# Rework of the expert phase: a tighter item bound, more item widths, later initial loads and clear, and a new place for narrow items' look-ahead row transposes

A Trainium2 kernel in raw Bass, reviewed for correctness before it was run.

## The reference

~~~python
import math
import jax, jax.numpy as jnp
from jax import lax
import numpy as np
D_MODEL = 1024
BATCH = 1
SEQ = 1024
DEPTH = 1
N_MIXERS = 2
N_ATTN_LAYERS = (DEPTH + N_MIXERS - 1) // N_MIXERS
N_CONV_LAYERS = DEPTH // N_MIXERS
HEAD_DIM = 64
N_Q_HEADS = D_MODEL // HEAD_DIM
N_KV_HEADS = 4
GQA_GROUP = N_Q_HEADS // N_KV_HEADS
WINDOW = 128
Q_DIM = N_Q_HEADS * HEAD_DIM
KV_DIM = N_KV_HEADS * HEAD_DIM
QKV_DIM = Q_DIM + 2 * KV_DIM
NUM_BUCKETS = 32
MAX_EXACT = NUM_BUCKETS // 2
MAX_DISTANCE = 128
CONV_CHANNELS = D_MODEL
CONV_WIDTH = 31
N_EXPERTS = 32
TOP_K = 4
D_EXPERT = D_MODEL
SWIGLU_LIMIT = 7.0
SWIGLU_ALPHA = 1.702
EXPERT_BLOCK = 128
NORM_EPS = 1e-5
NEG_INF = -1e30
kernel_name = "hybrid_swa_conformer_moe_adaln"
def _rmsnorm(x, g):
    xf = x.astype(jnp.float32)
    y = xf * lax.rsqrt(jnp.mean(xf * xf, axis=-1, keepdims=True) + NORM_EPS)
    return (y * g.astype(jnp.float32)).astype(x.dtype)
def _layernorm(x, g, b):
    xf = x.astype(jnp.float32)
    mu = jnp.mean(xf, axis=-1, keepdims=True)
    var = jnp.mean(jnp.square(xf - mu), axis=-1, keepdims=True)
    y = (xf - mu) * lax.rsqrt(var + NORM_EPS)
    return (y * g.astype(jnp.float32) + b.astype(jnp.float32)).astype(x.dtype)
def _band_geometry():
    dist = jnp.arange(WINDOW)[:, None] + WINDOW - jnp.arange(2 * WINDOW)[None, :]
    n = jnp.maximum(dist, 0)
    nf = jnp.maximum(n, 1).astype(jnp.float32)
    large = MAX_EXACT + (jnp.log(nf / MAX_EXACT) / math.log(MAX_DISTANCE / MAX_EXACT)
                         * (NUM_BUCKETS - MAX_EXACT)).astype(jnp.int32)
    large = jnp.minimum(large, NUM_BUCKETS - 1)
    bucket = jnp.where(n < MAX_EXACT, n, large)
    return dist, bucket
def _rel_bias(table):
    _, bucket = _band_geometry()
    bias = table[bucket]
    return jnp.transpose(bias, (2, 0, 1)).reshape(N_KV_HEADS, GQA_GROUP, WINDOW, 2 * WINDOW)
def _sliding_window_attention(h, w_qkv, b_qkv, w_o, b_o, sinks, rel_bias):
    bsz, seq, _ = h.shape
    nb = seq // WINDOW
    qkv = h @ w_qkv + b_qkv
    q, k, v = jnp.split(qkv, [Q_DIM, Q_DIM + KV_DIM], axis=-1)
    q = q.reshape(bsz, nb, WINDOW, N_KV_HEADS, GQA_GROUP, HEAD_DIM) * (HEAD_DIM ** -0.5)
    k = k.reshape(bsz, nb, WINDOW, N_KV_HEADS, HEAD_DIM)
    v = v.reshape(bsz, nb, WINDOW, N_KV_HEADS, HEAD_DIM)
    pad = ((0, 0), (1, 0), (0, 0), (0, 0), (0, 0))
    kw = jnp.concatenate([jnp.pad(k, pad)[:, :-1], k], axis=2)
    vw = jnp.concatenate([jnp.pad(v, pad)[:, :-1], v], axis=2)
    scores = jnp.einsum('bnqhgd,bnshd->bnhgqs', q, kw).astype(jnp.float32)
    scores = scores + rel_bias.astype(jnp.float32)[None, None]
    dist, _ = _band_geometry()
    in_window = (dist >= 0) & (dist < WINDOW)
    key_pos = jnp.arange(nb)[:, None] * WINDOW + jnp.arange(2 * WINDOW)[None, :] - WINDOW
    valid = in_window[None] & (key_pos >= 0)[:, None, :]
    scores = jnp.where(valid[None, :, None, None], scores, NEG_INF)
    sink = sinks.astype(jnp.float32).reshape(N_KV_HEADS, GQA_GROUP)[None, None, :, :, None, None]
    sink = jnp.broadcast_to(sink, scores.shape[:-1] + (1,))
    probs = jax.nn.softmax(jnp.concatenate([scores, sink], axis=-1), axis=-1)[..., :-1]
    out = jnp.einsum('bnhgqs,bnshd->bnqhgd', probs.astype(vw.dtype), vw)
    return out.reshape(bsz, seq, Q_DIM) @ w_o + b_o
def _conformer_conv(h, w_in, b_in, w_dw, b_dw, ln_g, ln_b, w_out, b_out):
    u = h @ w_in + b_in
    a, g = jnp.split(u, 2, axis=-1)
    u = a * jax.nn.sigmoid(g)
    y = lax.conv_general_dilated(u, w_dw[:, None, :], window_strides=(1,),
                                 padding=[(CONV_WIDTH - 1, 0)],
                                 dimension_numbers=('NWC', 'WIO', 'NWC'),
                                 feature_group_count=CONV_CHANNELS) + b_dw
    y = jax.nn.silu(_layernorm(y, ln_g, ln_b))
    return y @ w_out + b_out
def _clamped_swiglu(u):
    glu, lin = jnp.split(u, 2, axis=-1)
    glu = jnp.minimum(glu, SWIGLU_LIMIT)
    lin = jnp.clip(lin, -SWIGLU_LIMIT, SWIGLU_LIMIT)
    return glu * jax.nn.sigmoid(SWIGLU_ALPHA * glu) * (lin + 1.0)
def _moe(h, w_r, b_r, w_in, b_in, w_out, b_out):
    bsz, seq, d = h.shape
    n_tok = bsz * seq
    n_slot = n_tok * TOP_K
    hf = h.reshape(n_tok, d)
    logits = hf @ w_r + b_r
    top_val, top_idx = lax.top_k(logits, TOP_K)
    gates = jax.nn.softmax(top_val.astype(jnp.float32), axis=-1).astype(h.dtype)
    flat_e = top_idx.reshape(-1)
    flat_t = jnp.repeat(jnp.arange(n_tok, dtype=jnp.int32), TOP_K)
    flat_g = gates.reshape(-1)
    order = jnp.argsort(flat_e)
    se = flat_e[order]
    counts = jnp.bincount(flat_e, length=N_EXPERTS)
    padded = (counts + EXPERT_BLOCK - 1) // EXPERT_BLOCK * EXPERT_BLOCK
    ustart = jnp.cumsum(counts) - counts
    pend = jnp.cumsum(padded)
    pstart = pend - padded
    dest = pstart[se] + jnp.arange(n_slot) - ustart[se]
    n_pad = n_slot + N_EXPERTS * EXPERT_BLOCK
    n_blk = n_pad // EXPERT_BLOCK
    tok_pad = jnp.zeros((n_pad,), jnp.int32).at[dest].set(flat_t[order])
    g_pad = jnp.zeros((n_pad,), h.dtype).at[dest].set(flat_g[order])
    blk_e = jnp.minimum(jnp.searchsorted(pend, jnp.arange(n_blk) * EXPERT_BLOCK, side='right'),
                        N_EXPERTS - 1)
    xs = hf[tok_pad].reshape(n_blk, EXPERT_BLOCK, d)
    def expert_block(args):
        xb, e = args
        u = xb @ w_in[e] + b_in[e]
        return _clamped_swiglu(u) @ w_out[e] + b_out[e]
    ys = lax.map(expert_block, (xs, blk_e)).reshape(n_pad, d)
    out = jnp.zeros((n_tok, d), h.dtype).at[tok_pad].add(ys * g_pad[:, None])
    return out.reshape(bsz, seq, d)
def setup_inputs(seed: int = 0) -> dict:
    key = jax.random.key(seed)
    ks = jax.random.split(key, 32)
    D, E, F = D_MODEL, N_EXPERTS, D_EXPERT
    nrm = lambda k, shape, s: jax.random.normal(k, shape, jnp.float32) * s
    return {
        "x": nrm(ks[0], (BATCH, SEQ, D), 1.0),
        "c": nrm(ks[1], (BATCH, D), 1.0),
        "w_mod": nrm(ks[2], (DEPTH, D, 6 * D), 0.5 * D ** -0.5),
        "b_mod": nrm(ks[3], (DEPTH, 6 * D), 0.02),
        "norm_mix_g": 1.0 + nrm(ks[4], (DEPTH, D), 0.02),
        "norm_ffn_g": 1.0 + nrm(ks[5], (DEPTH, D), 0.02),
        "attn_w_qkv": nrm(ks[6], (N_ATTN_LAYERS, D, QKV_DIM), D ** -0.5),
        "attn_b_qkv": nrm(ks[7], (N_ATTN_LAYERS, QKV_DIM), 0.02),
        "attn_w_o": nrm(ks[8], (N_ATTN_LAYERS, Q_DIM, D), Q_DIM ** -0.5),
        "attn_b_o": nrm(ks[9], (N_ATTN_LAYERS, D), 0.02),
        "attn_sinks": nrm(ks[10], (N_ATTN_LAYERS, N_Q_HEADS), 0.5),
        "rel_bias_table": nrm(ks[11], (NUM_BUCKETS, N_Q_HEADS), 0.5),
        "conv_w_in": nrm(ks[12], (N_CONV_LAYERS, D, 2 * CONV_CHANNELS), D ** -0.5),
        "conv_b_in": nrm(ks[13], (N_CONV_LAYERS, 2 * CONV_CHANNELS), 0.02),
        "conv_w_dw": nrm(ks[14], (N_CONV_LAYERS, CONV_WIDTH, CONV_CHANNELS), CONV_WIDTH ** -0.5),
        "conv_b_dw": nrm(ks[15], (N_CONV_LAYERS, CONV_CHANNELS), 0.02),
        "conv_ln_g": 1.0 + nrm(ks[16], (N_CONV_LAYERS, CONV_CHANNELS), 0.02),
        "conv_ln_b": nrm(ks[17], (N_CONV_LAYERS, CONV_CHANNELS), 0.02),
        "conv_w_out": nrm(ks[18], (N_CONV_LAYERS, CONV_CHANNELS, D), CONV_CHANNELS ** -0.5),
        "conv_b_out": nrm(ks[19], (N_CONV_LAYERS, D), 0.02),
        "router_w": nrm(ks[20], (DEPTH, D, E), D ** -0.5),
        "router_b": nrm(ks[21], (DEPTH, E), 0.01),
        "moe_w_in": nrm(ks[22], (DEPTH, E, D, 2 * F), D ** -0.5),
        "moe_b_in": nrm(ks[23], (DEPTH, E, 2 * F), 0.02),
        "moe_w_out": nrm(ks[24], (DEPTH, E, F, D), F ** -0.5),
        "moe_b_out": nrm(ks[25], (DEPTH, E, D), 0.02),
        "final_norm_g": 1.0 + nrm(ks[26], (D,), 0.02),
    }
def reference(x, c, w_mod, b_mod, norm_mix_g, norm_ffn_g, attn_w_qkv, attn_b_qkv, attn_w_o, attn_b_o,
              attn_sinks, rel_bias_table, conv_w_in, conv_b_in, conv_w_dw, conv_b_dw, conv_ln_g, conv_ln_b,
              conv_w_out, conv_b_out, router_w, router_b, moe_w_in, moe_b_in, moe_w_out, moe_b_out,
              final_norm_g):
    rel_bias = _rel_bias(rel_bias_table)
    c_act = jax.nn.silu(c)
    for i in range(DEPTH):
        mod = c_act @ w_mod[i] + b_mod[i]
        sh_m, sc_m, g_m, sh_f, sc_f, g_f = jnp.split(mod, 6, axis=-1)
        h = _rmsnorm(x, norm_mix_g[i]) * (1.0 + sc_m[:, None]) + sh_m[:, None]
        j = i // N_MIXERS
        if i % N_MIXERS == 0:
            m = _sliding_window_attention(h, attn_w_qkv[j], attn_b_qkv[j], attn_w_o[j], attn_b_o[j],
                                          attn_sinks[j], rel_bias)
        else:
            m = _conformer_conv(h, conv_w_in[j], conv_b_in[j], conv_w_dw[j], conv_b_dw[j],
                                conv_ln_g[j], conv_ln_b[j], conv_w_out[j], conv_b_out[j])
        x = x + g_m[:, None] * m
        h = _rmsnorm(x, norm_ffn_g[i]) * (1.0 + sc_f[:, None]) + sh_f[:, None]
        x = x + g_f[:, None] * _moe(h, router_w[i], router_b[i], moe_w_in[i], moe_b_in[i],
                                     moe_w_out[i], moe_b_out[i])
    return _rmsnorm(x, final_norm_g)
_drawn_inputs = setup_inputs
def setup_inputs(seed=0):
    import zlib
    import numpy as np
    out = dict(_drawn_inputs(seed))
    spreads = {}
    factors = {'norm_mix_g': 8.0,
     'norm_ffn_g': 3.404,
     'attn_b_qkv': 6.055,
     'attn_b_o': 5.728,
     'attn_sinks': 59.876,
     'router_b': 21.902,
     'moe_b_in': 8.0,
     'moe_b_out': 41.676,
     'final_norm_g': 7.717}
    for name, (base, spread) in spreads.items():
        noise = np.random.default_rng([zlib.crc32(name.encode()), seed]).standard_normal(out[name].shape)
        drawn = base * np.exp(spread * noise) if base else spread * noise
        out[name] = __import__('jax').numpy.asarray(drawn.astype(out[name].dtype))
    for name, factor in factors.items():
        out[name] = (out[name] * factor).astype(out[name].dtype)
    return out
~~~

## The kernel before

This version passed the check below.

Parts that the change does not touch are left out, as marked.

~~~python
import numpy as np
import concourse.bass as bass
from concourse import mybir
from contextlib import ExitStack
P = 128
D = 1024
SEQ = 1024
KT = D // P
TT = SEQ // P
HD = 64
NQ, NKV, GRP = 16, 4, 4
QKV = 1536
NBUCKET = 32
E = 32
TOPK = 4
F = 1024
EPS = 1e-5
NEG = -1e30
UNITS = TT * NKV
RROW = 3 * P
ITEM = 256
NITEM = SEQ * TOPK // ITEM + E
WIDTHS = (128, 136, 144, 160, 176, 192, 224, 256)
NARROW = sum(w <= P for w in WIDTHS)
PIECE = 4096
NPIECE = 6
FIELDS = 5
NYG = 4
MCOLS = 512
NMOD = 6 * D // MCOLS
V_BMOD, V_GMIX, V_GFFN, V_BQKV, V_BO, V_N = 0, 48, 56, 64, 76, 84
def by_width(eng, width, body, first=0, end=None):
    end = len(WIDTHS) if end is None else end
    if end - first == 1:
        body(first)
        return
    mid = (first + end) // 2
    with eng.If(width < mid):
        by_width(eng, width, body, first, mid)
    with eng.Else():
        by_width(eng, width, body, mid, end)
def program(nc, x, c, w_mod, vecs, w_qkv, w_o, sinks, rel_table, router_w, router_b,
# ... lines 43 to 46 left out
    ALU = mybir.AluOpType
    ACT = mybir.ActivationFunctionType
    AX = mybir.AxisListType
    ctx = ExitStack()
    with ctx:
        def sb(name, shape, dt=f32):
            return ctx.enter_context(nc.sbuf_tensor(name, shape, dt))
        def sem(name):
            return ctx.enter_context(nc.semaphore(name))
        bias_rows_d = nc.dram_tensor("bias_rows_d", [NQ, P, RROW], f32).ap()
        xn_d = nc.dram_tensor("xn_d", [SEQ, D], f32).ap()
        list_d = nc.dram_tensor("list_d", [E * SEQ, 1], u32).ap()
        items_d = nc.dram_tensor("items_d", [NITEM + 1, FIELDS], i32).ap()
        y_d = nc.dram_tensor("y_d", [SEQ * TOPK + ITEM, D], f32).ap()
        ring = sb("ring", [P, NPIECE * PIECE])
        xr = sb("xr", [P, TT, D])
        U = sb("U", [P, 18432])
# ... lines 64 to 79 left out
        gboB = ring[:, 5 * PIECE + 3072:6 * PIECE]
        onehot = gboB.rearrange("p (t j e) -> p t j e", t=TT, j=TOPK)
        stages = [U[:, 0:PIECE], U[:, PIECE:2 * PIECE], piece(5), piece(3)]
        stage_of = [0, 1, 2, 3, 0, 1, 2, 0, 1, 2, 0, 1]
# ... lines 84 to 99 left out
        yT = U[:, 2048:4096].rearrange("p (k n) -> p k n", k=KT)
        ysb = U[:, 8192:10240].rearrange("p (b n) -> p b n", b=2)
        gbuf = U[:, 10240:10752].rearrange("p (b n) -> p b n", b=2)
        lbuf = [U[:, 10752:11008], U[:, 11008:11264], U[:, 14080:14336]]
# ... lines 104 to 106 left out
        biasT = U[:, 13312:14080].rearrange("p (e n) -> p e n", e=E)
        ohpos = U[:, 15360:16384].rearrange("p (t j e) -> p t j e", t=TT, j=TOPK)
        brow = U[:, 16900:17668].rearrange("p (r n) -> p r n", r=6)
        meta = U[:, 18236:18236 + FIELDS]
        metai = U[:, 18250:18250 + FIELDS].bitcast(i32)
        items = U[0:1, 17668:17668 + FIELDS * (NITEM + 1)].bitcast(i32)
        nrow = items[:, 3:4]
        idx = U[:, 17914:17916].bitcast(u32)
# ... lines 115 to 168 left out
        ps = ctx.enter_context(nc.psum_tensor("ps", [P, 8 * 512], f32))
# ... lines 170 to 227 left out
        STEPS = o_start(TT - 1) + 10
# ... lines 229 to 231 left out
        w_out_v = moe_w_out.rearrange("e (k p) (q n) -> e q p k n", p=P, n=512)
        def load_pieces_of(eng, e, p):
            if p < 4:
                dst = piece(p).rearrange("p (k s n) -> p k s n", k=KT, s=2)
                for s in range(2):
                    last = eng.dma_start(dst[:, :, s, :], w_in_v[e, p, :, :, s, :] if isinstance(e, int)
                                         else w_in_v[bass.ds(e, 1), p, :, :, s, :].rearrange("o p k n -> (o p) k n"))
                    last.then_inc(s_wl[p], 16)
            else:
                dst = piece(p).rearrange("p (k n) -> p k n", k=KT)
                src = w_out_v[e, p - 4] if isinstance(e, int) else \
                    w_out_v[bass.ds(e, 1), p - 4].rearrange("o p k n -> (o p) k n")
                eng.dma_start(dst, src).then_inc(s_wl[p], 16)
        def y_parts(wide):
            return [(1, 0, 1), (1, 1, 1), (0, 0, 1), (0, 1, 1)] if wide else [(0, 0, 3), (0, 1, 1)]
        steps_to = [2, 4, 6, 8, 12, 16]
        block = ctx.enter_context(nc.Block())
        @block.sync
        def _(sp):
# ... lines 251 to 292 left out
                src = bass.AP(tensor=bias_rows_d.tensor, offset=h * P * RROW + P - 1, ap=[[RROW - 1, P], [1, 2 * P]])
                sp.dma_start(relT[:, place, :], src).then_inc(s_T, 16)
            wo_v = w_o.rearrange("(k p) n -> p k n", p=P)
            for z in range(2):
                sp.wait_ge(s_qkv, len(groups) + (z + 1) * KT)
                sp.dma_start(wo[:, :, z * 512:z * 512 + 512], wo_v[:, :, z * 512:z * 512 + 512]).then_inc(s_wo[z], 16)
            def store_normed(t):
                sp.wait_ge(s_xn2, t + 1)
                sp.dma_start(xn_d[t * P:(t + 1) * P, :], xn2[:, t % 2, :]).then_inc(s_xnd[t % 2], 16)
            for t in range(TT - 2):
                store_normed(t)
            sp.wait_ge(s_pv, UNITS)
            sp.wait_ge(s_sadd, UNITS)
            sp.dma_start(brow[:, :, :], moe_b.rearrange("(r p) n -> p r n", p=P)).then_inc(s_brow, 16)
            sp.dma_start(fgB, final_g.partition_broadcast(P)).then_inc(s_late, 16)
            store_normed(TT - 2)
            store_normed(TT - 1)
            sp.wait_ge(s_op, 2 * TT)
            for p in (0, 1, 3, 4):
                load_pieces_of(sp, 0, p)
            sp.wait_ge(s_meta, 1)
            sp.dma_start(items_d, metai[0:NITEM + 1, :]).then_inc(s_itd, 16)
            sp.wait_ge(s_itd, 16)
            sp.dma_start(items, items_d.rearrange("(o i) n -> o (i n)", o=1)).then_inc(s_row, 16)
            sp.wait_ge(s_g, 32)
            load_pieces_of(sp, 0, 2)
            sp.wait_ge(s_yd, 1)
            load_pieces_of(sp, 0, 5)
            sp.wait_ge(s_row, 16)
            n_items = sp.value_load(nrow, min_val=1, max_val=NITEM)
            with sp.Fori(1, NITEM) as i:
                with sp.If(i < n_items):
                    e = sp.value_load(items[:, bass.ds(i * FIELDS, 1)], min_val=0, max_val=E - 1)
                    for p in range(NPIECE):
                        sp.wait_ge(s_mm, (i - 1) * 16 + steps_to[p])
                        load_pieces_of(sp, e, p)
            for t in range(TT):
                sp.wait_ge(s_ob, t + 1)
                sp.dma_start(out[t * P:(t + 1) * P, :], outb[:, t % 2, :]).then_inc(s_st[t % 2], 16)
            sp.wait_ge(s_st[0], TT // 2 * 16)
            sp.wait_ge(s_st[1], TT // 2 * 16)
        @block.gpsimd
        def _(pool):
            pc = [0]
            def link(ins):
# ... lines 338 to 352 left out
            def rstd_of(first, n):
                link(pool.tensor_scalar(var[:, first:first + n], ss[:, first:first + n], 1.0 / D, EPS, ALU.mult, ALU.add))
                return pool.tensor_tensor(out=rstd[:, first:first + n], in0=var[:, first:first + n],
                                          in1=mhalf[:, 0:n], op=ALU.pow)
            for t in range(TT):
                pool.wait_ge(s_sq, t + 1)
                rstd_of(t, 1).then_inc(s_rstd, 1)
            pool.wait_ge(s_gB, 1)
            for t in range(TT):
                pool.tensor_tensor(out=xr[:, t, :], in0=xr[:, t, :], in1=gboB, op=ALU.add).then_inc(s_xb, 1)
            pool.wait_ge(s_zero, 16)
            for n in range(TT + 3):
                if n < TT:
                    pool.wait_ge(s_sq2, n + 1)
                    rstd_of(TT + n, 1).then_inc(s_rstd2, 1)
                t = n - 3
                if t < 0:
                    continue
                if t == TT - 2:
                    pool.wait_ge(s_pv, UNITS)
                    pool.memset(ysb[:, :, :], 0.0).then_inc(s_clear, 1)
                pool.wait_ge(s_dest, t + 1)
                for j in range(TOPK):
                    n = t * TOPK + j
                    pool.indirect_dma_start(out=list_d, out_offset=bass.IndirectOffsetOnAxis(ap=dest[:, n:n + 1], axis=0),
                                            in_=tok_i[:, t:t + 1].bitcast(u32), in_offset=None).then_inc(s_sct, 16)
            pool.wait_ge(s_sct, TT * TOPK * 16)
            for b in range(2):
                pool.wait_ge(s_xnd[b], TT // 2 * 16)
            def load_ids(start):
                with nc.allow_non_contiguous_dma(reason="one id per partition"):
                    src = list_d[bass.ds(start, ITEM), :].rearrange("(b p) o -> p (b o)", p=P)
                    pool.dma_start(idx, src).then_inc(s_idx, 16)
            def gather_rows():
                for b in range(2):
                    pool.indirect_dma_start(out=xg[:, b, :], out_offset=None, in_=xn_d,
                                            in_offset=bass.IndirectOffsetOnAxis(ap=idx[:, b:b + 1], axis=0))\
                        .then_inc(s_g, 16)
            pool.wait_ge(s_clear, 1)
            pool.dma_start(y_d[0:1, 0:P], ysb[0:1, 0, 0:P]).then_inc(s_yst, 16)
            load_ids(0)
            pool.wait_ge(s_idx, 16)
            gather_rows()
            pool.wait_ge(s_row, 16)
            n_items = pool.value_load(nrow, min_val=1, max_val=NITEM)
            with pool.Fori(0, NITEM) as i:
                with pool.If(i < n_items):
                    start = pool.value_load(items[:, bass.ds(i * FIELDS + FIELDS + 1, 1)], min_val=0, max_val=E * SEQ - ITEM)
                    width = pool.value_load(items[:, bass.ds(i * FIELDS + 2, 1)], min_val=0, max_val=len(WIDTHS) - 1)
                    pool.wait_ge(s_g, (i + 1) * 32)
                    load_ids(start)
                    pool.wait_ge(s_idx, (i + 2) * 16)
                    pool.wait_ge(s_xtp, (i + 1) * 4)
                    pool.sem_inc(s_go, 1)
                    gather_rows()
                    first = pool.value_load(items[:, bass.ds(i * FIELDS + 4, 1)], min_val=0, max_val=SEQ * TOPK)
                    row = y_d[bass.ds(first, ITEM), :].rearrange("(b p) n -> p b n", p=P)
                    with pool.If(width < NARROW):
                        pool.wait_ge(s_ye, i * 5 + 9)
                        pool.dma_start(row[:, 0, :], ysb[:, 0, :]).then_inc(s_yst, 16)
                    with pool.If(width >= NARROW):
                        pool.wait_ge(s_ye, i * 5 + 9)
                        pool.dma_start(row, ysb[:, :, :]).then_inc(s_yst, 16)
            pool.wait_ge(s_yst, (n_items + 1) * 16)
            pool.sem_inc(s_go, 1)
            pool.wait_ge(s_yd, 1)
            def gather_outputs(t):
                if t >= NYG:
                    pool.wait_ge(s_acc, t - NYG + 1)
                    pool.sem_inc(s_go, 1)
                for j in range(TOPK):
                    n = t * TOPK + j
                    pool.indirect_dma_start(out=yg[:, t % NYG, j, :], out_offset=None, in_=y_d[0:SEQ * TOPK, :],
                                            in_offset=bass.IndirectOffsetOnAxis(ap=ydest[:, n:n + 1], axis=0))\
                        .then_inc(s_yg[t % NYG], 16)
# ... lines 428 to 435 left out
        def _(act):
# ... lines 437 to 469 left out
            for n in by_act:
                kind, m, h = groups[n]
                act.wait_ge(s_qkv, n + 1)
                if kind == "k":
                    for z in range(2):
                        part = slice(64 * z, 64 * z + 64)
                        last = act.activation(kT[part, 2 * m + z, h * 512:h * 512 + 512], bank(n % 4)[part, :], ACT.Identity,
                                              bias=vecT[part, V_BQKV + 8 + m:V_BQKV + 9 + m])
                else:
                    if m == 0:
                        act.wait_ge(s_msum, NMOD)
                    last = act.activation(qT[:, 0, m, :], bank(n % 4), ACT.Identity, scale=0.125, bias=bq8[:, m:m + 1])
                last.then_inc(s_qa, 1)
            def probs_evacuate(u):
                act.wait_ge(s_ptr, u + 1)
                if u >= 2:
                    act.wait_ge(s_pv, u - 1)
                src = bank(4).rearrange("p (h k n) -> p h k n", h=2, k=2)
                dst = probsT[:, u % 2, 0:512].rearrange("p (h k n) -> p h k n", h=2, k=2)
                lo_k = 0 if u // NKV else 1
                act.activation(dst[:, :, lo_k:, :], src[:, :, lo_k:, :], ACT.Copy).then_inc(s_pta, 1)
            def heads_evacuate(u):
# ... lines 492 to 495 left out
            def exps(u):
                z = 0 if u // NKV else P
                act.wait_ge(s_nm, u + 1)
                for r in range(GRP):
# ... lines 500 to 507 left out
            def h2_evacuate(t, h):
                act.wait_ge(s_x2, 2 * t + h + 1)
                if t >= 2 and h == 0:
                    act.wait_ge(s_lg, t - 1)
                for k in range(4 * h, 4 * h + 4):
# ... lines 513 to 516 left out
            for u in range(STEPS):
                if 1 <= u <= UNITS:
                    probs_evacuate(u - 1)
                if 2 <= u <= UNITS + 1:
                    heads_evacuate(u - 2)
                if u + 1 < UNITS:
                    exps(u + 1)
                if u - 1 in q_late:
# ... lines 525 to 539 left out
                    act.activation(xT[:, k, 0:n], bank(4 + k // 2 % 2)[:, (k % 2) * 256:(k % 2) * 256 + n], ACT.Identity,
                                   scale=Af[:, k:k + 1], bias=modT[:, 24 + k:25 + k]).then_inc(s_xT, 1)
            act.wait_ge(s_lg, TT)
            act.activation(yT[:, 7, 0:P], ident[:, :], ACT.Copy)
            act.activation(yT[:, 7, P:], ident[:, :], ACT.Copy).then_inc(s_me, 8)
            rows_evacuate(ITEM, range(4), 0)
            act.wait_ge(s_row, 16)
            n_items = act.value_load(nrow, min_val=1, max_val=NITEM)
            def item(i, n):
                rows_evacuate(n, range(4, 8), i * 4 + 2)
                for j in range(8):
                    act.wait_ge(s_gr, i * 8 + j + 1)
                    act.activation(sbuf_[:, j % 2, 0:n], gbuf[:, j % 2, 0:n], ACT.Sigmoid, scale=1.702)\
                        .then_inc(s_sg, 1)
                for m in range(8):
                    act.wait_ge(s_mm, i * 16 + 8 + m + 1)
                    act.activation(yT[:, m, 0:n], bank(m % 4)[:, 0:n], ACT.Identity, scale=modT[:, 40 + m:41 + m],
                                   bias=bias_now[:, 16 + m:17 + m]).then_inc(s_me, 1)
                    if m == 4:
                        rows_evacuate(ITEM, range(4), i * 4 + 4)
            with act.Fori(0, NITEM) as i:
                with act.If(i < n_items):
                    width = act.value_load(items[:, bass.ds(i * FIELDS + 2, 1)], min_val=0, max_val=len(WIDTHS) - 1)
                    by_width(act, width, lambda w: item(i, WIDTHS[w]))
            for t in range(TT):
                act.wait_ge(s_acc, t + 1)
                if t:
                    act.wait_ge(s_sq3, t)
                act.activation(junk3, xr[:, t, :], ACT.Square, accum_out=ss[:, 16 + t:17 + t]).then_inc(s_sq3, 1)
        @block.vector
        def _(dve):
            vc = [0]
            def link(ins):
                vc[0] += 1
                ins.then_inc(s_v, 1)
                dve.wait_ge(s_v, vc[0])
            dve.wait_ge(s_cs, 1)
# ... lines 577 to 580 left out
            link(dve.tensor_copy(e_f[:, :], e_i[:, :]))
            dve.tensor_scalar(e1k[:, :], e_f[:, :], float(SEQ), None, ALU.mult)
            dve.wait_ge(s_vecT, 1)
            dve.tensor_scalar(bq8[:, :], vecT[:, V_BQKV:V_BQKV + 8], 0.125, None, ALU.mult)
# ... lines 585 to 589 left out
            def mod_sum_of(n):
# ... lines 591 to 596 left out
                for t in range(1, KT):
                    ins = dve.scalar_tensor_tensor(out=mod_sum[:, n % 2, :], in0=w[:, t, :], scalar=cA[:, t:t + 1],
                                                   in1=mod_sum[:, n % 2, :], op0=ALU.mult, op1=ALU.add)
                    if t < KT - 1:
                        link(ins)
                    else:
                        ins.then_inc(s_msum, 1)
            for n in range(4):
# ... lines 605 to 636 left out
            for n in range(2 * KT):
                k = n % KT
                col = modT[:, 16 + k:17 + k] if n < KT else gbo[:, k:k + 1]
                if n >= 2:
                    dve.wait_ge(s_bc, n - 1)
# ... lines 642 to 646 left out
            def scores_in(u):
                b, g = u // NKV, u % NKV
                z = 0 if b else P
                dve.wait_ge(s_sc, u + 1)
                if u >= 2:
# ... lines 652 to 661 left out
            def probs_out(u):
                lo_k = 0 if u // NKV else 1
                dve.wait_ge(s_ptr, u + 1)
                if u >= 2:
                    dve.wait_ge(s_pv, u - 1)
                src = bank(5).rearrange("p (h k n) -> p h k n", h=2, k=2)
                dst = probsT[:, u % 2, 512:1024].rearrange("p (h k n) -> p h k n", h=2, k=2)
# ... lines 669 to 671 left out
            def heads_out(u):
                dve.wait_ge(s_rec, u + 1)
                dve.wait_ge(s_pv, u + 1)
                if u >= 2:
                    dve.wait_ge(s_ot, u - 1)
# ... lines 677 to 694 left out
            def choose(t):
# ... lines 696 to 700 left out
                link(dve.tensor_tensor(out=onehot[:, t, :, :],
                                       in0=idxf[:, 0:TOPK].rearrange("p (j o) -> p j o", o=1).to_broadcast([P, TOPK, E]),
                                       in1=e_f[:, :].rearrange("p (o e) -> p o e", o=1).to_broadcast([P, TOPK, E]),
                                       op=ALU.is_equal))
                dve.tensor_reduce(out=mask[:, t, :], in_=onehot[:, t, :, :].rearrange("p j e -> p e j"), axis=AX.X,
                                  op=ALU.add).then_inc(s_mask, 1)
                dve.wait_ge(s_mask, t + 1)
                if t:
                    link(dve.tensor_tensor(out=macc[:, t, :], in0=macc[:, t - 1, :], in1=mask[:, t, :], op=ALU.add))
                else:
                    link(dve.tensor_copy(macc[:, 0, :], mask[:, 0, :]))
            def places(t):
                dve.wait_ge(s_rank, t + 1)
                link(dve.tensor_tensor(out=pos[:, :], in0=bank(3)[:, 0:E], in1=e1k[:, :], op=ALU.add))
                link(dve.tensor_tensor(out=ohp[:, :, :], in0=onehot[:, t, :, :],
                                       in1=pos[:, :].rearrange("p (o e) -> p o e", o=1).to_broadcast([P, TOPK, E]),
                                       op=ALU.mult))
                link(dve.tensor_reduce(out=destf[:, t * TOPK:(t + 1) * TOPK], in_=ohp[:, :, :], axis=AX.X, op=ALU.add))
                dve.tensor_copy(dest[:, t * TOPK:(t + 1) * TOPK], destf[:, t * TOPK:(t + 1) * TOPK]).then_inc(s_dest, 1)
            scores_in(0)
            for u in range(STEPS):
                if 1 <= u <= UNITS:
                    probs_out(u - 1)
                if u + 1 < UNITS:
                    scores_in(u + 1)
                if u in place_at:
                    places(place_at[u])
                if u - 1 in o_half:
                    residual(*o_half[u - 1])
                if 1 <= u <= UNITS:
                    heads_out(u - 1)
                if u in normed:
# ... lines 733 to 738 left out
            link(dve.tensor_scalar(nb, cnt, 0.0, None, ALU.is_gt))
            for over in range(ITEM, SEQ, ITEM):
                link(dve.scalar_tensor_tensor(out=nb, in0=cnt, scalar=float(over), in1=nb, op0=ALU.is_gt, op1=ALU.add))
            link(dve.tensor_scalar(nb[:, 0:1], nb[:, 0:1], 1.0, None, ALU.max))
# ... lines 743 to 756 left out
            link(dve.scalar_tensor_tensor(out=mine, in0=ends, scalar=p_f[:, 0:1], in1=le, op0=ALU.is_gt, op1=ALU.mult))
            dve.scalar_tensor_tensor(out=lo[:, 12, :], in0=rel, scalar=float(ITEM), in1=e1k[:, :], op0=ALU.mult, op1=ALU.add)
            dve.scalar_tensor_tensor(out=lo[:, 13, :], in0=rel, scalar=float(ITEM), in1=ystarts, op0=ALU.mult, op1=ALU.add)
            link(dve.scalar_tensor_tensor(out=lo[:, 14, :], in0=rel, scalar=-float(ITEM), in1=cnt, op0=ALU.mult, op1=ALU.add))
            for col, src in ((0, e_f[:, :]), (1, lo[:, 12, :]), (4, lo[:, 13, :]), (2, lo[:, 14, :])):
                link(dve.scalar_tensor_tensor(out=junk, in0=mine, scalar=1.0, in1=src, op0=ALU.mult, op1=ALU.mult,
                                              accum_out=meta[:, col:col + 1]))
            link(dve.tensor_copy(junk[:, 0:1], meta[:, 2:3]))
            link(dve.tensor_scalar(meta[:, 2:3], junk[:, 0:1], float(WIDTHS[0]), None, ALU.is_gt))
            for w in WIDTHS[1:-1]:
                link(dve.scalar_tensor_tensor(out=meta[:, 2:3], in0=junk[:, 0:1], scalar=float(w), in1=meta[:, 2:3],
                                              op0=ALU.is_gt, op1=ALU.add))
# ... lines 769 to 772 left out
            link(dve.tensor_tensor(out=ohpos[:, :, :, :].rearrange("p t j e -> p (t j) e"),
                                   in0=onehot[:, :, :, :].rearrange("p t j e -> p (t j) e"),
                                   in1=val.rearrange("p (o e) -> p o e", o=1).to_broadcast([P, TT * TOPK, E]), op=ALU.mult))
            link(dve.tensor_reduce(out=ydf, in_=ohpos[:, :, :, :].rearrange("p t j e -> p (t j) e"), axis=AX.X, op=ALU.add))
            link(dve.tensor_tensor(out=ydf, in0=ydf, in1=destf[:, :], op=ALU.add))
            dve.tensor_copy(ydest, ydf).then_inc(s_yd, 1)
            link(dve.tensor_tensor(out=gates[:, :, :], in0=top8[:, :, 0:TOPK],
                                   in1=top8[:, :, 0:1].to_broadcast([P, TT, TOPK]), op=ALU.subtract))
            dve.engine_nop().then_inc(s_lv, 1)
            dve.wait_ge(s_bt, 1)
            bsrc = bank(0, 2)[:, 0:768].rearrange("p (e n) -> p e n", e=E)
            dve.tensor_copy(biasT[:, :, 0:8], bsrc[:, :, 0:8])
            dve.tensor_scalar(biasT[:, :, 8:16], bsrc[:, :, 8:16], 1.0, None, ALU.add)
            link(dve.tensor_tensor(out=biasT[:, :, 16:24], in0=bsrc[:, :, 16:24],
                                   in1=modT[:, 40:48].rearrange("p (o n) -> p o n", o=1).to_broadcast([P, E, 8]), op=ALU.mult))
            dve.engine_nop().then_inc(s_bT, 1)
            dve.wait_ge(s_ge, 1)
            link(dve.tensor_reduce(out=gsum, in_=gates[:, :, :], axis=AX.X, op=ALU.add))
            link(dve.reciprocal(gsum, gsum))
            link(dve.tensor_tensor(out=gates[:, :, :], in0=gates[:, :, :],
                                   in1=gsum.rearrange("p (t o) -> p t o", o=1).to_broadcast([P, TT, TOPK]), op=ALU.mult))
            dve.engine_nop().then_inc(s_ye, 3)
            dve.wait_ge(s_row, 16)
            n_items = dve.value_load(nrow, min_val=1, max_val=NITEM)
            before = vc[0]
            def last_tile_out(i):
                dve.wait_ge(s_ytp, i * 5 + 1)
                dve.tensor_copy(ysb[:, 1, 7 * P:], bank(7)[:, 0:P])
                dve.tensor_copy(ysb[:, 0, 7 * P:], bank(7)[:, 3 * P:4 * P]).then_inc(s_ye, 1)
            def item(i, e, n, wide):
                k = [0]
                per_item = 1 + 8
                def link_i(ins):
                    k[0] += 1
                    ins.then_inc(s_v, 1)
                    dve.wait_ge(s_v, i * per_item + (before + k[0]))
                last_tile_out(i)
                link_i(dve.tensor_copy(bias_now, biasT[:, bass.ds(e, 1), :].rearrange("p o n -> p (o n)")))
                def up(j):
                    dve.wait_ge(s_mm, i * 16 + j + 1)
# ... lines 813 to 822 left out
                for j in range(9):
                    if j < 8:
                        up(j)
                    if j >= 1:
                        activate(j - 1)
                dve.wait_ge(s_yst, i * 16 + 16)
                so_far = 1
                for b, h, done in y_parts(wide):
                    rows = n - P if b else P
                    cols = 512 - h * P
                    so_far += done
                    dve.wait_ge(s_ytp, i * 5 + so_far)
                    dve.tensor_copy(ysb[0:rows, b, h * 512:h * 512 + cols], bank((4 if b else 6) + h)[0:rows, 0:cols])\
                        .then_inc(s_ye, done)
            with dve.Fori(0, NITEM) as i:
                with dve.If(i < n_items):
                    e = dve.value_load(items[:, bass.ds(i * FIELDS, 1)], min_val=0, max_val=E - 1)
                    width = dve.value_load(items[:, bass.ds(i * FIELDS + 2, 1)], min_val=0, max_val=len(WIDTHS) - 1)
                    by_width(dve, width, lambda w: item(i, e, WIDTHS[w], w >= NARROW))
                    with dve.If(i >= n_items - 1):
                        last_tile_out(i + 1)
# ... lines 844 to 856 left out
            for t in range(TT + 1):
                if t < TT:
                    dve.wait_ge(s_yg[t % NYG], 64 * (t // NYG + 1))
                    for j in range(TOPK):
                        ins = dve.scalar_tensor_tensor(out=xr[:, t, :], in0=yg[:, t % NYG, j, :], scalar=gates[:, t, j:j + 1],
                                                       in1=xr[:, t, :], op0=ALU.mult, op1=ALU.add)
                        if j < TOPK - 1:
                            link_last(ins)
                        else:
                            ins.then_inc(s_acc, 1)
                if t >= 1:
                    finish(t - 1)
        @block.tensor
        def _(pe):
# ... lines 871 to 887 left out
            for t in range(TT):
                pe.wait_ge(s_xn, t + 1)
                for h in range(2):
                    n = 2 * t + h
                    if n >= 4:
                        pe.wait_ge(s_htv if h else s_hta, (n - 4) // 2 + 1)
                    for k in range(4):
                        last = pe.transpose(bank(n % 4)[:, k * P:(k + 1) * P],
# ... lines 896 to 943 left out
            def pv_product(u):
# ... lines 945 to 949 left out
                for place in range(GRP):
                    first = 0 if b else 1
                    for kb in range(first, 2):
                        last = pe.matmul(bank(6)[:, place * HD:(place + 1) * HD],
                                         probsT[:, u % 2, (place * 2 + kb) * P:(place * 2 + kb + 1) * P],
                                         vv[:, b - 1 + kb, g * HD:(g + 1) * HD], start=(kb == first), stop=(kb == 1))
                last.then_inc(s_pv, 1)
            def heads_transpose(u):
                pe.wait_ge(s_o, u + 1)
# ... lines 959 to 967 left out
            def o_product(t, h):
# ... lines 969 to 971 left out
                if t or h:
                    pe.wait_ge(s_x1, 2 * t + h)
                else:
                    pe.wait_ge(s_qa, len(by_act) + 2 * KT)
                for k in range(KT):
# ... lines 977 to 1006 left out
            for u in range(STEPS):
                if u < UNITS:
                    probs_transpose(u)
                if 1 <= u <= UNITS:
                    pv_product(u - 1)
                if u + 2 < UNITS:
                    scores_product(u + 2)
                if u in q_late:
# ... lines 1015 to 1021 left out
                if u in rank_at:
                    ranks(rank_at[u])
                if 1 <= u <= UNITS:
                    heads_transpose(u - 1)
            pe.wait_ge(s_dest, TT)
# ... lines 1027 to 1030 left out
            last.then_inc(s_bt, 1)
            def rows_transpose(n, kp):
                for k in range(2):
                    for b in range(2 if n > P else 1):
                        rows = min(n - b * P, P)
                        at = k * 256 + b * P
                        last = pe.transpose(bank(4 + kp % 2)[:, at:at + rows],
                                            xg[0:rows, b, (2 * kp + k) * P:(2 * kp + k + 1) * P], ident[0:rows, 0:rows])
                last.then_inc(s_xtp, 1)
            def last_tile_transpose(i):
                pe.wait_ge(s_me, i * 8 + 8)
                pe.wait_ge(s_ye, i * 5 + 3)
                pe.transpose(bank(7)[:, 0:P], yT[:, 7, P:2 * P], ident[:, :])
                pe.transpose(bank(7)[:, 3 * P:4 * P], yT[:, 7, 0:P], ident[:, :]).then_inc(s_ytp, 1)
            pe.wait_ge(s_bT, 1)
            pe.wait_ge(s_g, 32)
            rows_transpose(ITEM, 0)
            rows_transpose(ITEM, 1)
            pe.wait_ge(s_row, 16)
            n_items = pe.value_load(nrow, min_val=1, max_val=NITEM)
            def item(i, n, wide):
                pe.wait_ge(s_wl[0], i * 32 + 32)
                def up_product(j, s, k):
                    w = piece(j // 2).rearrange("p (k s n) -> p k s n", k=KT, s=2)
                    return pe.matmul(bank(j % 4)[:, s * 256:s * 256 + n], w[:, k, s, (j % 2) * P:(j % 2 + 1) * P],
                                     xT[:, k, 0:n], start=(k == 0), stop=(k == KT - 1))
                for k in range(KT):
                    pe.wait_ge(s_xT, i * 8 + k + 1)
                    for j in range(4):
                        if k == 0 and j == 2:
                            pe.wait_ge(s_wl[1], i * 32 + 32)
                        if k == 0 and j == 3:
                            pe.wait_ge(s_me, i * 8 + 8)
                        up_product(j, 0, k)
                    if k in (1, 2):
                        if k == 1:
                            pe.wait_ge(s_ye, i * 5 + 1)
                        else:
                            pe.wait_ge(s_xT, i * 8 + 4)
                        rows_transpose(n, k + 1)
                    if k == 2:
                        last_tile_transpose(i)
# ... lines 1073 to 1078 left out
                            up_product(j, 0, k)
                    for k in range(KT):
                        last = up_product(j, 1, k)
                    last.then_inc(s_mm, 1)
                for m in range(8):
                    if m % 4 == 0:
                        pe.wait_ge(s_wl[4 + m // 4], i * 16 + 16)
                    if m < 4:
                        pe.wait_ge(s_je, i * 8 + m + 5)
                    else:
                        pe.wait_ge(s_me, i * 8 + m + 5)
                    w = piece(4 + m // 4).rearrange("p (k n) -> p k n", k=KT)
                    for k in range(KT):
                        if m == 0:
                            pe.wait_ge(s_act, i * 8 + k + 1)
                        last = pe.matmul(bank(m % 4)[:, 0:n], w[:, k, (m % 4) * P:(m % 4 + 1) * P], actT[:, k, 0:n],
                                         start=(k == 0), stop=(k == KT - 1))
                    last.then_inc(s_mm, 1)
                    if m == 4:
                        pe.wait_ge(s_g, i * 32 + 64)
                        rows_transpose(ITEM, 0)
                        rows_transpose(ITEM, 1)
                pe.wait_ge(s_me, i * 8 + 15)
                if wide:
                    pe.sem_inc(s_pego, 1)
                for b, h, done in y_parts(wide):
                    rows = n - P if b else P
                    for m in range(4 * h, 4 + 3 * h):
                        last = pe.transpose(bank((4 if b else 6) + h)[0:rows, (m % 4) * P:(m % 4 + 1) * P],
                                            yT[:, m, b * P:b * P + rows], ident[:, :])
                    last.then_inc(s_ytp, done)
            with pe.Fori(0, NITEM) as i:
                with pe.If(i < n_items):
                    width = pe.value_load(items[:, bass.ds(i * FIELDS + 2, 1)], min_val=0, max_val=len(WIDTHS) - 1)
                    by_width(pe, width, lambda w: item(i, WIDTHS[w], w >= NARROW))
                    with pe.If(i >= n_items - 1):
                        last_tile_transpose(i + 1)
def relative_constants():
    r = np.arange(RROW)
    dist = 2 * P - 1 - r
    n = np.maximum(dist, 0)
    exact = NBUCKET // 2
    large = exact + (np.log(np.maximum(n, 1) / exact) / np.log(P / exact) * (NBUCKET - exact) + 1e-9).astype(np.int64)
    bucket = np.where(n < exact, n, np.minimum(large, NBUCKET - 1))
    inside = (dist >= 0) & (dist < P)
    rows = ((bucket[None, :] == np.arange(NBUCKET)[:, None]) & inside[None, :]).astype(np.float32)
    fill = np.where(inside, np.float32(0), np.float32(NEG)).astype(np.float32)
    return rows, np.broadcast_to(fill, (NQ, RROW)).copy()
def kernel(x, c, w_mod, b_mod, norm_mix_g, norm_ffn_g, attn_w_qkv, attn_b_qkv, attn_w_o, attn_b_o,
           attn_sinks, rel_bias_table, conv_w_in, conv_b_in, conv_w_dw, conv_b_dw, conv_ln_g, conv_ln_b,
# ... lines 1129 to 1149 left out
    for name, a in ins.items():
        a = np.ascontiguousarray(a)
        arrays[f"in_{name}"] = a
        args.append(nc.dram_tensor(f"in_{name}", a.shape, mybir.dt.from_np(a.dtype), kind="ExternalInput").ap())
    args.append(nc.dram_tensor("out_0", (SEQ, D), mybir.dt.float32, kind="ExternalOutput").ap())
    program(nc, *args)
    r = _run(nc, [arrays], core_ids=[0])
    return r.results[0]["out_0"].reshape(1, SEQ, D)
~~~

## The change

The change shortens the mixture-of-experts part. It bounds the number of 256-row items more tightly and adds widths 152, 168, 184 and 208, so less padding is multiplied. At the phase start, the gather of the first rows goes ahead of the clear of `ysb` and of the load of weight piece 4. In narrow items the transposes of the next item's rows move behind the output transposes, and the ScalarE evacuation moves behind its last output column, so neither stalls the down projection.

~~~diff
--- before.py
+++ after.py
@@ -18,10 +18,10 @@
 NEG = -1e30
 UNITS = TT * NKV
 RROW = 3 * P
 ITEM = 256
-NITEM = SEQ * TOPK // ITEM + E
-WIDTHS = (128, 136, 144, 160, 176, 192, 224, 256)
+NITEM = (SEQ * TOPK + E * (ITEM - 1)) // ITEM
+WIDTHS = (128, 136, 144, 152, 160, 168, 176, 184, 192, 208, 224, 256)
 NARROW = sum(w <= P for w in WIDTHS)
 PIECE = 4096
 NPIECE = 6
 FIELDS = 5
@@ -307,16 +307,17 @@
             sp.dma_start(fgB, final_g.partition_broadcast(P)).then_inc(s_late, 16)
             store_normed(TT - 2)
             store_normed(TT - 1)
             sp.wait_ge(s_op, 2 * TT)
-            for p in (0, 1, 3, 4):
+            for p in (0, 1, 3):
                 load_pieces_of(sp, 0, p)
             sp.wait_ge(s_meta, 1)
             sp.dma_start(items_d, metai[0:NITEM + 1, :]).then_inc(s_itd, 16)
             sp.wait_ge(s_itd, 16)
             sp.dma_start(items, items_d.rearrange("(o i) n -> o (i n)", o=1)).then_inc(s_row, 16)
             sp.wait_ge(s_g, 32)
             load_pieces_of(sp, 0, 2)
+            load_pieces_of(sp, 0, 4)
             sp.wait_ge(s_yd, 1)
             load_pieces_of(sp, 0, 5)
             sp.wait_ge(s_row, 16)
             n_items = sp.value_load(nrow, min_val=1, max_val=NITEM)
@@ -367,11 +368,8 @@
                     rstd_of(TT + n, 1).then_inc(s_rstd2, 1)
                 t = n - 3
                 if t < 0:
                     continue
-                if t == TT - 2:
-                    pool.wait_ge(s_pv, UNITS)
-                    pool.memset(ysb[:, :, :], 0.0).then_inc(s_clear, 1)
                 pool.wait_ge(s_dest, t + 1)
                 for j in range(TOPK):
                     n = t * TOPK + j
                     pool.indirect_dma_start(out=list_d, out_offset=bass.IndirectOffsetOnAxis(ap=dest[:, n:n + 1], axis=0),
@@ -387,13 +385,15 @@
                 for b in range(2):
                     pool.indirect_dma_start(out=xg[:, b, :], out_offset=None, in_=xn_d,
                                             in_offset=bass.IndirectOffsetOnAxis(ap=idx[:, b:b + 1], axis=0))\
                         .then_inc(s_g, 16)
-            pool.wait_ge(s_clear, 1)
-            pool.dma_start(y_d[0:1, 0:P], ysb[0:1, 0, 0:P]).then_inc(s_yst, 16)
             load_ids(0)
             pool.wait_ge(s_idx, 16)
             gather_rows()
+            pool.wait_ge(s_pv, UNITS)
+            pool.memset(ysb[:, :, :], 0.0).then_inc(s_clear, 1)
+            pool.wait_ge(s_clear, 1)
+            pool.dma_start(y_d[0:1, 0:P], ysb[0:1, 0, 0:P]).then_inc(s_yst, 16)
             pool.wait_ge(s_row, 16)
             n_items = pool.value_load(nrow, min_val=1, max_val=NITEM)
             with pool.Fori(0, NITEM) as i:
                 with pool.If(i < n_items):
@@ -554,9 +554,9 @@
                 for m in range(8):
                     act.wait_ge(s_mm, i * 16 + 8 + m + 1)
                     act.activation(yT[:, m, 0:n], bank(m % 4)[:, 0:n], ACT.Identity, scale=modT[:, 40 + m:41 + m],
                                    bias=bias_now[:, 16 + m:17 + m]).then_inc(s_me, 1)
-                    if m == 4:
+                    if m == (4 if n > P else 7):
                         rows_evacuate(ITEM, range(4), i * 4 + 4)
             with act.Fori(0, NITEM) as i:
                 with act.If(i < n_items):
                     width = act.value_load(items[:, bass.ds(i * FIELDS + 2, 1)], min_val=0, max_val=len(WIDTHS) - 1)
@@ -790,8 +790,9 @@
             link(dve.tensor_reduce(out=gsum, in_=gates[:, :, :], axis=AX.X, op=ALU.add))
             link(dve.reciprocal(gsum, gsum))
             link(dve.tensor_tensor(out=gates[:, :, :], in0=gates[:, :, :],
                                    in1=gsum.rearrange("p (t o) -> p t o", o=1).to_broadcast([P, TT, TOPK]), op=ALU.mult))
+            dve.wait_ge(s_clear, 1)
             dve.engine_nop().then_inc(s_ye, 3)
             dve.wait_ge(s_row, 16)
             n_items = dve.value_load(nrow, min_val=1, max_val=NITEM)
             before = vc[0]
@@ -1047,8 +1048,12 @@
             rows_transpose(ITEM, 0)
             rows_transpose(ITEM, 1)
             pe.wait_ge(s_row, 16)
             n_items = pe.value_load(nrow, min_val=1, max_val=NITEM)
+            def next_rows_transpose(i):
+                pe.wait_ge(s_g, i * 32 + 64)
+                rows_transpose(ITEM, 0)
+                rows_transpose(ITEM, 1)
             def item(i, n, wide):
                 pe.wait_ge(s_wl[0], i * 32 + 32)
                 def up_product(j, s, k):
                     w = piece(j // 2).rearrange("p (k s n) -> p k s n", k=KT, s=2)
@@ -1093,12 +1098,10 @@
                             pe.wait_ge(s_act, i * 8 + k + 1)
                         last = pe.matmul(bank(m % 4)[:, 0:n], w[:, k, (m % 4) * P:(m % 4 + 1) * P], actT[:, k, 0:n],
                                          start=(k == 0), stop=(k == KT - 1))
                     last.then_inc(s_mm, 1)
-                    if m == 4:
-                        pe.wait_ge(s_g, i * 32 + 64)
-                        rows_transpose(ITEM, 0)
-                        rows_transpose(ITEM, 1)
+                    if wide and m == 4:
+                        next_rows_transpose(i)
                 pe.wait_ge(s_me, i * 8 + 15)
                 if wide:
                     pe.sem_inc(s_pego, 1)
                 for b, h, done in y_parts(wide):
@@ -1106,8 +1109,10 @@
                     for m in range(4 * h, 4 + 3 * h):
                         last = pe.transpose(bank((4 if b else 6) + h)[0:rows, (m % 4) * P:(m % 4 + 1) * P],
                                             yT[:, m, b * P:b * P + rows], ident[:, :])
                     last.then_inc(s_ytp, done)
+                if not wide:
+                    next_rows_transpose(i)
             with pe.Fori(0, NITEM) as i:
                 with pe.If(i < n_items):
                     width = pe.value_load(items[:, bass.ds(i * FIELDS + 2, 1)], min_val=0, max_val=len(WIDTHS) - 1)
                     by_width(pe, width, lambda w: item(i, WIDTHS[w], w >= NARROW))
~~~

## The check

The check is the build for the chip, then a run in the instruction-level simulator with its race detector on. The run must end, and the outputs must be finite and agree with the reference within bounds. The ways it can end:

A. it passes
B. a data race: two accesses to the same memory (SBUF, PSUM or DRAM) that nothing orders, a PSUM bank conflict among them
C. a semaphore race: a wait that different increments can meet, or an increment or clear that is not ordered with a wait and can change what the wait sees
D. deadlock or hang: instructions wait on each other for ever, whether the build finds the cycle, the simulator stops, or the run times out
E. NaN or inf turns up in an output or on the way
F. wrong values: finite, but they differ from the reference by more than the check allows
G. a read of memory that was never written or still holds another tile's data, or an access out of bounds
H. the build refuses the kernel: no space, an operand or instruction that the hardware rules do not allow, or a check of the builder such as low-precision accumulation
I. the chip stops the program with an error

## The review, before the run

**Item bound.** `NITEM` falls from 48 to (4096 + 32·255)//256 = 47. Each expert contributes ceil(c/256) items, and expert 0 at least 1. That is at most (c+255)/256, or 1 for expert 0 when it is empty, an excess of 1/256. Even 32 such excesses keep the sum below 48, so 47 holds. The table has 48 rows. Pool reads row i+1 ≤ 47, and `items` ends at 17668 + 240 = 17908, below `idx` at 17914.

**Widths.** There are twelve entries and `NARROW` stays 1. The index counts thresholds in `WIDTHS[0]` and `WIDTHS[1:-1]`, so it is at most 11, matching `max_val=len(WIDTHS) - 1`. The four extra links come before `before = vc[0]`, and `per_item` stays 9. The new second-block heights 24, 40, 56 and 80 start at partition 0, like the old 8 to 128.

**Look-ahead transposes, narrow items.**
- ScalarE tests `n > P` and TensorE tests `w >= NARROW`; both single out width 128.
- `s_xtp` still gains 2 at the start and 4 per item. Pool's `(i + 1) * 4` is met after kp 3. ScalarE's base `i * 4 + 4` names the next two increments.
- Banks 4 and 5 last held kp 2 and 3, and TensorE has passed `s_xT` ≥ i·8+8 by then. Narrow output transposes use only banks 6 and 7. DVE reads of 4 and 5 from a wide predecessor are covered by `pe.wait_ge(s_ye, i * 5 + 1)`. No bank and quadrant is accessed by two engines at the same time, which the Trainium skill's page on PSUM says would be an error.
- `xT` is overwritten after `s_mm` ≥ i·16+16, when all up products have finished.
- The next item's kp 2 and 3 wait for `s_xT` ≥ i·8+2 and i·8+4 in that item's numbering, so both banks have been drained.
- No cycle: the output transposes need `s_me` ≥ i·8+15, from column 6. Column 7 needs only the down product. The evacuation then needs the transposes, which need `s_g` ≥ i·32+64. Pool issues that gather before it waits to store item i.

**Last narrow item.** This deserves the least trust. ScalarE's look-ahead evacuation used to precede its final `s_me`; now it follows. The chain `s_me`, last tile, store, `s_yst`, `gather_outputs` therefore no longer covers those `xT` writes. An alias of `yg` with `xT` would race.

`yg` needs 4·4·1024 = 16384 columns. `fgB` stays live to the end and is loaded only after `s_pv`, so it appears to share `U`; that leaves no room for `yg` there. The ring is free by then, and the weight pieces fill it during the loop, so `xT` is not in it. `outb` should follow ScalarE's final squares, which come later in its own order. The layout lines are not shown, so this is inference.

**Clear of `ysb`.**
- Before, `s_g` implied that the memset had finished. Now DVE has its own `dve.wait_ge(s_clear, 1)` before any write to `ysb`.
- The dummy store reads columns 0:128 while `last_tile_out(0)` writes 896:1024. All other copies wait for `s_yst` ≥ 16.
- The first gather no longer follows Pool's own `s_pv` wait. It follows `s_xnd` ≥ 64 on both parities, whose last stores SP issues after `sp.wait_ge(s_pv, UNITS)`, so the ordering survives.
- After issuing its scatters, Pool needs only `s_sct`, `s_xnd`, `s_idx` and `s_pv` to reach the memset. DVE's part in those is done before it waits, so there is no deadlock.

**Piece 4.** It loads later than before, after `s_g` ≥ 32. That event does not depend on the piece, and TensorE still waits for `s_wl[4]` ≥ i·16+16.

**Uninitialised reads and numerics.** Look-ahead evacuation covers 256 gathered rows. `ysb` starts at zero and `yT[:, 7]` starts as the identity. Overlapping stores stay ordered through `s_yst`. The arithmetic per valid row is unchanged.

Chances: A 86%, B 6%, C 1%, D 3%, E 0.5%, F 1.5%, G 1%, H 0.8%, I 0.2%.

Forecast: A.

## The result

The version passed the check.

## Which parts matter

Each of these was run through the same check:

- the change without its part at lines 371 to 392 (from `if t == TT - 2:`) of the kernel before: failed with a data race ("RaceCondition: Single-core race (core 0) / READ(U) without proper synchronization with prior op WRITE(U) which is Pool instruction #93, but this READ is only synchronized with Pool instructions through #80. The current op is SDMA packets on SWDGE queue 0 (qPoolDynamic) engines 0,1,2,3,4,5,6,7,8,9,10,11,12,13,14,15 (#37 on engine 0). / Prior Instruction I-490 :  PL Memset wait:S[pv_product]>=32 out=[dt.float32@U_set+8192:[[18432, 128], [1, 2048]]] mode=Const constant=0  update:S[y_buffer_cleared]++1")
- the change without its part at lines 396 to 558 (from `pool.wait_ge(s_row, 16)`) of the kernel before: deadlocked ("DeadlockException: Deadlock detected! / simulate(): machine quiescent with 11 timeline(s) still parked — deadlock: /   core 0 I-11473: parked on SemWait { wait: SyncWait { sync_type: semaphore, id: 198, ant_name: Some("step_product"), wait_mode: sem_ge_reg, wait_value: None, wait_reg: Some("SP_tmp_191") }, receive_overhead_ns: 0 }")

## Why

**The clear of `ysb`.** Pool now runs one memset, after the first gather, and its next lines are `pool.wait_ge(s_clear, 1)` and the small store from `ysb`. As `s_clear` starts at 0 and rises once, a threshold of 1 can only mean that memset.

The first run shows how little would break this. It keeps the old memset and store and also gains the new ones. The old memset has already raised `s_clear` to 1, so the second wait for 1 passes at once and the second store is not ordered after the second memset.

The numbers fit. Between the two memsets Pool issues eight scatters (t = 6 and 7), the first store, the id load and two gathers. That is twelve instructions, so #80 is the first memset and #93 the second, if bare waits carry no number. On the queue, 32 scatters, one store, one id load and two gathers come before the second store, besides any that the omitted lines issue earlier, so #37 is likely the second store.

**DVE's new wait.** In DVE's code, `dve.wait_ge(s_clear, 1)` stands directly before `dve.engine_nop().then_inc(s_ye, 3)`. Previously the gather followed the clear, so rows reaching TensorE implied a cleared `ysb`. Now, for DVE's first write, only this wait says so; the later copies also wait for `s_yst`, whose first increment follows the clear. TensorE needs `s_ye` ≥ 3 before `last_tile_transpose(0)`, and `last_tile_out(0)`, the first DVE write to `ysb`, waits for that transpose. Without the wait, memset and copy should race (not run).

**The second run.** It has neither the old nor the new memset, so nothing raises `s_clear`.
- DVE stops before it raises `s_ye`.
- TensorE, in item 0 at k = 1, stands at `pe.wait_ge(s_ye, i * 5 + 1)`, ahead of every `s_mm` increment shown.
- SP, in trip i = 1, stands at its first wait, `s_mm` ≥ 2.

The printed wait on `step_product` fits. This is a wait whose increment is missing, not a cycle.

That run also leaves ScalarE's evacuation at m = 4 while TensorE's narrow transposes come late. In code order ScalarE would need those transposes before columns 5 and 6. TensorE stands earlier, at `pe.wait_ge(s_me, i * 8 + 15)`, which needs column 6. That would be a true cycle, but the missing clear stops the run before it; alone it is not run.

**Narrow items.** Both engines moved together: `if m == (4 if n > P else 7):` and `if not wide:`. Counts hold. `s_xtp` is 2 at the start and 4 per item, so Pool's `(i + 1) * 4` is met after kp 3. The gather then brings `s_g` to i·32+64, before Pool waits for the outputs.

Wide items keep the early place for a reason. Their output transposes write banks 4 and 5, and `s_me` ≥ i·8+15 comes after ScalarE's evacuation because that stands at m = 4, before column 6. Narrow outputs use banks 6 and 7. Moving wide items too would need other ordering (not run).

**First gather.** It no longer follows Pool's own `s_pv` wait. It needs `s_xnd` ≥ 64 on both parities, and the last stores, t = 6 and 7, come after `sp.wait_ge(s_pv, UNITS)`.

**Item bound.** 4096 + 32·255 = 12256, and 12256 // 256 = 47. An empty expert 0 exceeds its term by 1/256. No other expert does, and 12257/256 is still below 48.

**Not settled.** The bound, the new widths, the piece 4 order and the DVE wait were not left out separately. Nothing shown tells which widths the drawn inputs used, or whether the last item was narrow. No timing is shown.

## On a chip

The simulator follows only the widths that the inputs select, so an unused `by_width` branch was built but not executed; this rests on the code. On a chip, two engines accessing one PSUM bank and quadrant at the same time raise a collision error and can return wrong data, as the Trainium skill's page "PSUM — Partial Sum Buffer" states, so banks 4 to 7 depend on the semaphores in those branches too. No chip run is shown.

## The review in hindsight

The forecast was right. The step that decided it was noticing what the reordering had removed: "Before, `s_g` implied that the memset had finished. Now DVE has its own `dve.wait_ge(s_clear, 1)` before any write to `ysb`." The review then checked that Pool can reach the memset without DVE passing that wait. Both shown failures concern `s_clear`: a second increment makes its threshold stale, and no increment starves DVE. The review did not say that the threshold of 1 depends on exactly one memset being left.

Its no-cycle argument for narrow items is sound, and it noted that ScalarE and TensorE single out the same width. It did not spell out why wide items must keep the early place.

One sum is wrong. "Even 32 such excesses keep the sum below 48" gives 12256 + 32 = 12288, which is exactly 48 · 256. The bound holds because only expert 0 is raised to one item when empty, so there is at most one such excess: 12256 + 1 = 12257 is below 48 · 256.

Its least trusted place, ScalarE's look-ahead writes after a last narrow item, gave no error in this run. Whether the run reached it is not shown.

## What to carry to other kernels

When a clear moves to after work that used to follow it, look for the readers and writers that were ordered only through that work, and give each a wait of its own. Count every increment of the semaphore behind such a wait: one left over from the old place makes a threshold of 1 pass too early, which the first run reports as a race, and none at all starves the waiter, which the second run reports as a deadlock. A move like this has two halves, taking out the old place and putting in the new, and here neither run with only one of them passed.
